# A change to a kernel

A Trainium2 kernel in raw Bass. Each change is traced through the code before it is run; then its result is given, and at the end why.

## The inputs

From the reference program:

~~~python
D_MODEL = 1024
BATCH = 1
SEQ = 2048
DEPTH = 2
DEC_BATCH = 8
DEC_SEQ = 8
PAST_LEN = 16384
PAGE_SIZE = 128
N_EVEN = (DEPTH + 1) // 2
N_ODD = DEPTH // 2
RET_HEADS = 4
RET_DK = 64
RET_DV = 128
RET_CHUNK = 64
RET_ROPE_BASE = 10000.0
RET_Q = RET_HEADS * RET_DK
RET_V = RET_HEADS * RET_DV
RWKV_HEADS = 8
RWKV_N = 64
RWKV_W = RWKV_HEADS * RWKV_N
RWKV_LORA_W = 64
RWKV_LORA_A = 64
RWKV_GN_EPS = 64e-5
SHIFT_W = 3 * RWKV_W + RWKV_LORA_W + RWKV_LORA_A
GDN_HEADS = 8
GDN_DK = 128
GDN_DV = 128
GDN_CONV = 4
GDN_CHUNK = 64
GDN_QK = GDN_HEADS * GDN_DK
GDN_VW = GDN_HEADS * GDN_DV
GDN_QKV = 2 * GDN_QK + GDN_VW
E_IN = 2 * RET_Q + 2 * RET_V + SHIFT_W + RWKV_W
E_MIX = RET_V + RWKV_W
O_IN = GDN_QKV + GDN_VW + 2 * GDN_HEADS
O_MIX = GDN_VW
NORM_EPS = 1e-6
L2_EPS = 1e-12
kernel_name = 'hybrid_retention_rwkv7_gdn_step'
~~~

The reference program's inputs, by name, type and shape:

~~~text
x_prompt: float32 [1, 2048, 1024]
x_sample: float32 [8, 8, 1024]
state_ret: float32 [1, 8, 4, 64, 128]
state_rwkv: float32 [1, 8, 8, 64, 64]
state_shift: float32 [1, 8, 1664]
state_gdn: float32 [1, 8, 8, 128, 128]
state_conv: float32 [1, 8, 3, 3072]
norm_e: float32 [1, 1024]
w_in_e: float32 [1, 1024, 3712]
rwkv_mu: float32 [1, 1664]
rwkv_w0: float32 [1, 512]
rwkv_w2: float32 [1, 64, 512]
rwkv_a0: float32 [1, 512]
rwkv_a2: float32 [1, 64, 512]
rwkv_kk: float32 [1, 512]
rwkv_ka: float32 [1, 512]
rwkv_rk: float32 [1, 8, 64]
rwkv_ln_w: float32 [1, 512]
rwkv_ln_b: float32 [1, 512]
ret_norm_w: float32 [1, 512]
w_out_e: float32 [1, 1024, 1024]
norm_o: float32 [1, 1024]
w_in_o: float32 [1, 1024, 4112]
gdn_conv_w: float32 [1, 4, 3072]
gdn_a_log: float32 [1, 8]
gdn_dt_bias: float32 [1, 8]
gdn_norm_w: float32 [1, 128]
w_out_o: float32 [1, 1024, 1024]
final_norm: float32 [1024]
~~~

## The kernel

This version passes the check below. Parts that the changes do not touch are left out, as marked.

~~~python
import concourse.bass as bass
import numpy as np
from concourse import mybir
from contextlib import ExitStack
F32 = mybir.dt.float32
F32R = mybir.dt.float32r
ALU = mybir.AluOpType
ACT = mybir.ActivationFunctionType
AXX = mybir.AxisListType.X
P = 128
D = 1024
KD = D // P
SEQ, DEC_B, DEC_T = 2048, 8, 8
# ... lines 14 to 23 stand in the diff
W = WH * WN
NSH = (3 * W + 128) // P
E_TOK = 2 * RH * RDK + 2 * RH * RDV + W
GH, GD = 8, 128
NQ = 3 * GH
GCONV = 4
HALO = GCONV - 1
# ... lines 31 to 37 stand in the diff
def end_phase(nc, sems):
# ... lines 39 to 63 stand in the diff
        def sb(n, shape):
# ... lines 65 to 107 stand in the diff
            nc.gpsimd.memset(eps[:], NORM_EPS)
            nc.gpsimd.memset(ident[:], 0.0)
# ... lines 110 to 326 stand in the diff
    return ap.unsqueeze(len(shape)).to_broadcast(shape + [n])
def bc1(ap, n):
    shape = list(ap.shape)
    return ap.unsqueeze(1).to_broadcast([shape[0], n] + shape[1:])
LEVELS = [1 << j for j in range(7)]
def seg_tables(seg):
    t = np.arange(P)
    same = (t[:, None] // seg) == (t[None, :] // seg)
    strict = (same & (t[:, None] < t[None, :])).astype(np.float32)
    incl = (same & (t[:, None] <= t[None, :])).astype(np.float32)
# ... lines 337 to 344 left out
        for half in range(2):
# ... lines 346 to 357 left out
def first_blocks(dve, nc, IL, TT, lev, done):
# ... lines 359 to 361 left out
    nc.vector.tensor_tensor(TT[:, :, 1, :], IL[:], bc1(lev[:, 0:P], 8), ALU.mult).then_inc(done, 1)
LT_COLS = 8 * P
Q = 32
# ... lines 365 to 376 left out
def rotary_table():
    half = RDK // 2
    step = np.arange(half, dtype=np.float32) * (np.float32(1.0) / np.float32(half - 1))
# ... lines 380 to 387 left out
def mix_even_phase(nc, t_in, out):
    ctx = ExitStack()
    sems = []
    with ctx:
        def sb(n, shape):
            return ctx.enter_context(nc.sbuf_tensor(f"me_{n}", shape, F32))
        def sem(n):
            return new_semaphore(nc, sems, f"me_{n}")
        tok = [sb(f"tok{j}", [P, E_TOK]) for j in range(2)]
        sh = [sb(f"sh{j}", [P, NSH, P + 1]) for j in range(2)]
        rot = [sb(f"rot{j}", [P, RDK]) for j in range(2)]
        x_sb = [sb(f"x{j}", [P, D]) for j in range(2)]
# ... lines 400 to 404 left out
        par = sb("par", [P, NSH + 5 * 4])
# ... lines 406 to 408 left out
        ident = lev[:, 7 * P:8 * P]
# ... lines 410 to 426 left out
        ks = sb("ks", [P, RH, RDK])
        att = sb("att", [P, RH, P])
        s_ret = sb("s_ret", [P, 2, 2, RDV])
        xs = sb("xs", [P, NSH, P])
# ... lines 431 to 458 left out
        last = sb("last", [P, NSH])
# ... lines 460 to 472 left out
        s_w = sem("output_weights_loaded")
        s_in = [sem(f"tile{j}_loaded") for j in range(2)]
        s_x = [sem(f"x{j}_loaded") for j in range(2)]
# ... lines 476 to 536 left out
        def _(sp):
            def load_in(j, row):
                for dst, src in ((sh[j][:], t_in["ch_e"][:, :, bass.ds(row + (FRONT - 1), P + 1)]),
                                 (tok[j][:], t_in["tok_e"][bass.ds(row, P), :]), (rot[j][:], t_in["rot"][bass.ds(row, P), :])):
                    sp.dma_start(dst, src).then_inc(s_in[j], 16)
            def load_x(j, row):
                sp.dma_start(x_sb[j][:], t_in["x"][bass.ds(row, P), :]).then_inc(s_x[j], 16)
            def store(t, row):
                t.wait("h_ready")
                sp.dma_start(out["h"][bass.ds(row, P), :], x_sb[t.half][:]).then_inc(E["h_stored"], 16)
            load_in(0, 0)
            for dst, src in ((tab, "tab_e"), (lev, "lev"), (pair, "pair"), (seqs, "seqs"), (par, "par_e"),
                             (rows, "rows_e"), (lora, "lora")):
                sp.dma_start(dst[:], t_in[src]).then_inc(s_c, 16)
# ... lines 551 to 553 left out
            sp.dma_start(w_out[:], t_in["w_out_e"]).then_inc(s_w, 16)
            def step(prev, row):
                for name in ("xs_ready", "gates_ready", "ret_delta_ready"):
                    prev.wait(name)
                load_in(prev.half, row + 2 * P)
                store(prev, row)
                sp.wait_ge(E["h_stored"], prev.n0 * 16)
                load_x(prev.half, row + 2 * P)
# ... lines 562 to 566 left out
            for name in ("xs_ready", "gates_ready", "ret_delta_ready"):
                sp.wait_ge(E[name], PT + 1)
            sp.wait_ge(s_p2c, 4 * PT)
            sp.wait_ge(s_setup2, 1)
            for dst, src in ((tab[:], "tab_s"), (shift_in[:], "shift_s_in"), (srw, "rwkv_s_in"), (sre[1], "ret_s_in1")):
                sp.dma_start(dst, t_in[src]).then_inc(s_smp, 16)
            store(fixed(sp, PT), (PT - 1) * P)
            for half in range(2):
                p0 = 64 * half
                sp.dma_start(out["ret_p"][p0:p0 + 64], s_ret[p0:p0 + 64, :, half, :]).then_inc(s_so, 16)
                sp.dma_start(out["rwkv_p"][p0:p0 + 64], s_wk[p0:p0 + 64, :, half, :]).then_inc(s_so, 16)
            sp.dma_start(out["shift_p"], last[:]).then_inc(s_so, 16)
            sp.wait_ge(E["h_stored"], 16 * PT)
            sp.dma_start(sre[0], t_in["ret_s_in0"]).then_inc(s_smp0, 16)
# ... lines 581 to 588 left out
            sp.wait_ge(E["h_stored"], 16 * NT)
        @block.gpsimd
        def _(pool):
            def mul(o, a, b):
                return nc.gpsimd.tensor_tensor(o, a, b, ALU.mult)
            def prep(t):
# ... lines 595 to 613 left out
                mul(ks[:], qk[:, 4:8, :], bc(T("kdec"), RDK)).then_inc(E["k_scaled"], 1)
# ... lines 615 to 620 left out
                mul(z[:], z[:], bc(par[:, 29:33], P)).then_inc(E["bonus_in"], 1)
# ... lines 622 to 633 left out
            def main(prev, t, nxt):
                if nxt:
                    prep(nxt)
                else:
                    nc.gpsimd.tensor_copy(last[:], sh[1][:, :, P]).then_inc(s_setup2, 1)
# ... lines 639 to 642 left out
            for n in ("rotated", "k_scaled", "q_scaled", "bonus_in", "ret_mixed"):
                pool.sem_inc(E[n], 1)
# ... lines 645 to 648 left out
            pool.wait_ge(s_in[0], (NT + 1) // 2 * N_IN)
# ... lines 650 to 659 left out
        def _(act):
            def A(o, i, f, **kw):
                return nc.scalar.activation(o, i, f, **kw)
            def turned_q_k(t):
# ... lines 664 to 666 left out
                A(qkT[:], heads(bk[0], P), ACT.Copy).then_inc(E["qkT_written"], 1)
            def inputs(t):
# ... lines 669 to 671 left out
                A(tw[64:P, :], xs[64:P, NSH - 1, :], ACT.Copy).then_inc(E["lora_in"], 1)
# ... lines 673 to 708 left out
            def squares(t):
# ... lines 710 to 779 left out
        def _(dve):
# ... lines 781 to 796 left out
            def shift(t):
# ... lines 798 to 805 left out
                last_row, row, new, flat = shift_of(t)
# ... lines 807 to 810 left out
            def shifted(t):
                last_row, row, new, flat = shift_of(t)
# ... lines 813 to 863 left out
            def ret_state(t):
                if not t.sample:
                    t.wait("ret_delta_ready")
                    for b in range(2):
                        for half in range(2):
                            p0 = 64 * half
# ... lines 870 to 877 left out
            def products(t):
                j = t.half
                if not t.sample:
                    t.wait("exps_ready")
                    tt(wk_flat, wk_flat, bc(emid[j][:], 2 * WN), M).then_inc(E["mid_scaled"], 1)
                t.before("y_ready")
                for k in range(4):
                    dve.wait_ge(s_p1, t.four + (k + 1))
                    two = bk[2 + k][:].rearrange("p (h w c) -> p h w c", h=2, w=2)
                    h0 = k // 2 * 4 + k % 2
                    for h in range(2):
                        a = h0 + 2 * h
                        stt(IL[:, a, :], two[:, h, 0, :], n2[j][:, a:a + 1], T("strict"), M, M)
                    tt(G2T[:, h0:h0 + 3:2, :], two[:, :, 1, :], bc1(T("incl"), 2), M).then_inc(s_p1c, 1)
                first_blocks(dve, nc, IL, TT, lev, E["first_T"])
                for k in range(4):
                    dve.wait_ge(s_p2, t.four + (k + 1))
                    h0 = k // 2 * 4 + k % 2
                    tt(MG[:, h0:h0 + 3:2].rearrange("p h w c -> p h (w c)"), heads(bk[(6, 7, 0, 1)[k]], 2 * P),
                       bc1(tab[:, 0:2 * P], 2), M).then_inc(s_p2c, 1)
                dve.drain()
# ... lines 899 to 1139 left out
            def product(t, banks, side, done):
                for k in range(0, 4, 2):
                    for b in (k, k + 1):
                        for h in range(2):
                            p0 = 64 * h
                            last_op = mm(bk[banks[k + h]][:, (b - k) * 256:(b - k + 1) * 256], BK[p0:p0 + 64, side, b, :],
                                         KR[t.half][p0:p0 + 64, b].rearrange("p w c -> p (w c)"))
                            if b > k:
                                last_op.then_inc(done, 1)
            def products(t):
                t.wait("n2_ready")
                t.wait("tok_written")
                t.before("wk_state_new")
                t.wait("o_copied")
                product(t, (2, 3, 4, 5), 0, s_p1)
                if not t.sample:
                    t.wait("ret_state_new")
                t.before("y_copied")
                t.before("u_scaled")
                product(t, (6, 7, 0, 1), 1, s_p2)
                t.wait("first_T")
                pe.wait_ge(s_p1c, t.four + 4)
                for h in range(WH):
                    last_op = turn(bk[2 + h // 4][:, h % 4 * P:(h % 4 + 1) * P], TT[:, h, 1, :])
                last_op.then_inc(E["first_turned"], 1)
                t.wait("T_written")
                pe.wait_ge(s_p2c, t.four + 4)
# ... lines 1167 to 1313 left out
    _, strict, incl = seg_tables(seg)
    same = (t[:, None] // seg == t[None, :] // seg).astype(np.float32)
    return np.concatenate([strict, incl, same - incl, same], 1)
def mix_odd_phase(nc, t_in, out):
    ctx = ExitStack()
    sems = []
    with ctx:
        def sb(n, shape):
            return ctx.enter_context(nc.sbuf_tensor(f"mo_{n}", shape, F32))
        def sem(n):
            return new_semaphore(nc, sems, f"mo_{n}")
        G, H = GH, GH
        CW = P + HALO
        tok = [sb(f"z{j}", [P, D]) for j in range(2)]
# ... lines 1328 to 1332 left out
        ident_sb = sb("ident", [P, P])
        ident = ident_sb[:]
# ... lines 1335 to 1338 left out
        fin = sb("fin", [P, D])
        alog = sb("alog", [P, 2 * H])
        eps = sb("eps", [P, 1])
# ... lines 1342 to 1364 left out
        R = sb("R", [P, H, GD])
        Wv = sb("Wv", [P, H, GD])
        Wd = sb("Wd", [P, H, GD])
        S = sb("S", [P, H, GD])
# ... lines 1369 to 1375 left out
        pieces = [cin1[:, k * D:(k + 1) * D] for k in range(3)] + [h_sb[1][:], tok[1][:]] + [sb("sg", [P, D])[:]] + [a[1][:].rearrange("p h c -> p (h c)") for a in (o1, tokK)]
# ... lines 1377 to 1394 left out
        s_w = sem("output_weights_loaded")
# ... lines 1396 to 1426 left out
        XB, YB = (7, 0), (1, 5)
# ... lines 1428 to 1485 left out
            def step(prev, conv, row):
                sp.wait_ge(s_conv, conv)
                load_in(prev.half, row + 2 * P)
                store(prev, row)
                sp.wait_ge(E["y_stored"], prev.n0 * 16)
                load_late(prev.half, row + 2 * P)
# ... lines 1492 to 1732 left out
        def _(dve):
# ... lines 1734 to 1750 left out
            def taps(t, k, which):
# ... lines 1752 to 1756 left out
                for tap in which:
                    for b in range(8 * k, 8 * k + 8):
                        src, dst = window(t, b, tap)
# ... lines 1760 to 1763 left out
            def silu(t, k):
                dve.wait_ge(s_th, t.three + (k + 1))
                part = c[:, 8 * k:8 * k + 8, :]
# ... lines 1767 to 1785 left out
            def products(t):
                s_ = scales[t.half]
                t.wait("decays_masked")
                for k in range(4):
                    dve.wait_ge(s_p, t.four + (k + 1))
                    two = bk[PB[k]][:].rearrange("p (h w c) -> p h w c", h=2, w=2)
                    tt(AT[:, 2 * k:2 * k + 2, :], two[:, :, 0, :], ED[:, 2 * k:2 * k + 2, :], M)
                    for h in range(2):
                        a = 2 * k + h
                        last_op = stt(IL[:, a, :], two[:, h, 1, :], s_.nbR2[:, a:a + 1], EDs[:, a, :], M, M)
                    last_op.then_inc(s_pc, 1)
                dve.drain()
                for g in range(4):
                    at = slice(g * Q, (g + 1) * Q)
                    tt(ILc[at], IL[at, :, at], bc1(blocks[at, 5, :], H), AD)
                dve.drain()
                tt(TA[:, :, 1, :], ILc[:], bc1(blocks[:, 0, :], H), M)
                dve.drain()
                nc.vector.transpose(TA[:, :, 0, :], TA[:, :, 1, :]).then_inc(E["first_T"], 1)
                if t.sample:
                    for q in range(2):
                        dve.wait_ge(s_ks, q + 1)
                        nc.vector.memset(gmq[:, 4 * q:4 * q + 4, :, NS:P], 0.0)
                        nc.vector.tensor_copy(gmq[:, 4 * q:4 * q + 4, :, 0:NS], bk[3 + q][:].rearrange("p (h w c) -> p h w c", h=4, w=2)).then_inc(s_ksc, 1)
                t.wait("ks_ready")
                t.wait("values_scaled")
                for h in range(H):
                    last_op = stt(R[:, h, :], bk[KB[h // 4]][:, h % 4 * P:(h % 4 + 1) * P], s_.negc[:, h:h + 1], tokV[:, h, :], M, AD)
                last_op.then_inc(E["rhs_ready"], 1)
# ... lines 1815 to 1827 left out
            def diagonals(t):
                for g in range(4):
                    at = slice(g * Q, (g + 1) * Q)
# ... lines 1831 to 1839 left out
            def gates(t):
                gf = gate[:].rearrange("p h c -> p (h c)")
                t.wait("gates_tanh")
                stt(gf, gf, 1.0, tok[t.half][:], AD, M).then_inc(E["gates_ready"], 1)
# ... lines 1844 to 1873 left out
            def final_norm(t):
# ... lines 1875 to 1878 left out
                stt(hj[:], hj[:], fs[:, 2:3], fin[:], M, M).then_inc(E["y_ready"], 1)
# ... lines 1880 to 1960 left out
            dve.sem_inc(s_pro, 1)
# ... lines 1962 to 1973 left out
            dve.sem_inc(s_pro, 1)
            for n in ("gs_ready", "gates_ready", "sums_read", "scales_ready", "first_T", "diagonals_copied", "rhs_ready", "w_ready", "wd_ready", "o_summed",
                      "state_new", "stats_ready", "mixed", "h_ready", "y_ready"):
                dve.sem_inc(E[n], 1)
            dve.wait_ge(s_pro, 6)
            dve.sem_inc(s_pro, 1)
# ... lines 1980 to 1996 left out
        def _(pe):
# ... lines 1998 to 2021 left out
            def products(t):
                t.wait("keys_written")
                t.wait("sums_read")
                t.before("o_summed")
                for k in range(4):
                    for h in (2 * k, 2 * k + 1):
                        last_op = mm(bk[PB[k]][:, h % 2 * 256:(h % 2 + 1) * 256], c[:, 8 + h, :], c[:, h:h + 9:8, :])
                    last_op.then_inc(s_p, 1)
                t.wait("values_written")
                if t.sample:
                    pe.wait_ge(s_smp, 16 * H)
                    for h in range(H):
                        for q in range(DEC_B):
                            o = bk[3 + h // 4][:, h % 4 * P:(h % 4 + 1) * P].rearrange("p (w c) -> p w c", w=2)
                            last_op = mm(o[:, :, 8 * q:8 * q + 8], sg[h][:, q, :], c[:, h:h + 9:8, 8 * q:8 * q + 8])
                        if h % 4 == 3:
                            last_op.then_inc(s_ks, 1)
                    pe.wait_ge(s_ksc, 2)
                else:
                    t.before("state_new")
                for which, base, name in ((1, KB, "ks_ready"), (0, QB, "qs_ready")):
                    for h in range(H):
                        o = bk[base[h // 4]][:, h % 4 * P:(h % 4 + 1) * P]
                        if t.sample:
                            last_op = mm(o, gmq[:, h, which, :], ident)
                        else:
                            last_op = mm(o, c[:, 8 * which + h, :], S[:, h, :])
                    last_op.then_inc(E[name], 1)
                t.wait("first_T")
                pe.wait_ge(s_pc, t.four + 4)
            def quarter(g):
                return slice(g * Q, (g + 1) * Q)
            def level_X(t, k, b):
                if b == 2 * Q:
                    t.wait("diagonals_copied")
                for q in range(2):
# ... lines 2058 to 2061 left out
                    pe.sem_inc(s_pass, 1)
                    for h in range(4 * q, 4 * q + 4):
                        e = h % 4
                        if b < Q:
                            for g in range(4):
                                at = quarter(g)
                                last_op = mm(bk[XB[q]][at, e * Q:(e + 1) * Q], ILc[at, h, :], TA[at, h, 0, :])
                        elif b == Q:
                            for g in (0, 2):
                                at, to = quarter(g), quarter(g + 1)
# ... lines 2072 to 2075 left out
            def level_T(t, k, b):
                for q in range(2):
                    pe.wait_ge(s_pxc[q], t.lv + (k + 1))
                    pe.sem_inc(s_pass, 1)
                    for h in range(4 * q, 4 * q + 4):
                        e = h % 4
                        if b < Q:
                            for g in range(4):
                                at = quarter(g)
                                mm(bk[YB[q]][at, e * 2 * Q:e * 2 * Q + Q], TA[at, h, 1, :], XA[at, h, :])
                            for g in range(4):
                                at = quarter(g)
                                last_op = mm(bk[YB[q]][at, e * 2 * Q + Q:(e + 1) * 2 * Q], XA[at, h, :], TA[at, h, 1, :])
                        elif b == Q:
                            cols = slice(e * Q, (e + 1) * Q)
# ... lines 2091 to 2101 left out
            def project(t, quarter):
                q, first = quarter // 2, quarter % 2 * (KD // 2)
                if quarter == 0:
                    t.wait("mixT_written")
                    pe.wait_ge(s_w, 16)
# ... lines 2107 to 2160 left out
            for n in ("diff_ready", "sums_ready", "keys_turned", "values_turned", "ks_ready", "qs_ready", "u_ready", "o_ready",
                      "state_delta_ready", "mix_turned", "projected"):
                pe.sem_inc(E[n], 1)
# ... lines 2164 to 2166 left out
            WP = PT * H
            gp_, gs_ = gall[:, 0:PT, 1, :], gall[:, PT, 1, :]
            for k, at in enumerate((P, 2 * P, 3 * P)):
                mm(bk[k][:, 0:WP], tp[:, at:at + P], gp_)
                mm(bk[k][:, WP:WP + H], tsm[:, at:at + P], gs_)
            last_op = mm(bk[3][:, 0:H * DEC_B], tp[:, 3 * P:4 * P], gseq[:].rearrange("p h q -> p (h q)"))
            last_op.then_inc(s_pro, 1)
            run(pe, prep, main, tail)
            for h in range(H):
                pe.wait_ge(s_m, h + 1)
                if h >= 2:
                    pe.wait_ge(s_mc, h - 1)
                for q in range(2):
                    values = Xq[h % 2][:, 4 * q:4 * q + 4, :].rearrange("p q v -> p (q v)")
# ... lines 2181 to 2201 stand in the diff
    def row(v):
        return np.broadcast_to(v[None], (P, v.shape[-1]))
    x = np.zeros((ROWS, D), np.float32)
    x[:SEQ] = a["x_prompt"][0]
    x[SEQ:SEQ + NS] = a["x_sample"].reshape(NS, D)
    we, wo = a["w_in_e"][0], a["w_in_o"][0]
    c0 = 2 * RH * RDK + 2 * RH * RDV
# ... lines 2209 to 2218 stand in the diff
        lora=np.concatenate([a["rwkv_w2"][0], a["rwkv_a2"][0]], 0),
        rwkv_s_in=a["state_rwkv"][0].transpose(1, 3, 0, 2).reshape(4, P, DEC_B, WN).transpose(1, 0, 2, 3),
        ret_s_in0=rs[0], ret_s_in1=rs[1],
        shift_s_in=a["state_shift"][0].reshape(DEC_B, NSH, P).transpose(2, 1, 0),
        cw=a["gdn_conv_w"][0].reshape(GCONV, NQ, P).transpose(2, 0, 1),
        gw=row(a["gdn_norm_w"][0]), alog=row(np.concatenate([a["gdn_a_log"][0], a["gdn_dt_bias"][0]])),
        conv_s_in=a["state_conv"][0].reshape(DEC_B, HALO, NQ, P).transpose(3, 2, 0, 1),
        gdn_s_in=a["state_gdn"][0].transpose(2, 1, 0, 3),
        tab_e=even_tables(P), tab_s=even_tables(DEC_T), tab_op=odd_tables(P), tab_os=odd_tables(DEC_T),
        lev=level_tables(), blocks=block_tables(), ident=np.eye(P, dtype=np.float32), pair=pair_table(), seqs=seq_table(), rot=rotary_table())
SCRATCH = dict(tok_e=(COLS, E_TOK), ch_e=(P, NSH, FRONT + COLS), tok_o=(COLS, O_TOK), ch_o=(P, NQ, FRONT + COLS), h=(ROWS, D))
OUTS = dict(y=(COLS, D), ret_p=(P, 2, RDV), rwkv_p=(P, 4, WN), shift_p=(P, NSH), gdn_p=(P, GH, GD), conv_p=(P, NQ, HALO),
            ret_s0=(P, DEC_B, RDV), ret_s1=(P, DEC_B, RDV), rwkv_s=(P, 4, DEC_B, WN), shift_s=(P, NSH, DEC_B),
            gdn_s=(P, GH, DEC_B, GD), conv_s=(P, NQ, DEC_B, HALO))
def kernel(**inputs):
# ... lines 2234 to 2237 left out
    t_in = {k[3:]: nc.dram_tensor(k, v.shape, F32, kind="ExternalInput").ap() for k, v in arrays.items()}
    t_in.update({k: nc.dram_tensor(f"scratch_{k}", s, F32, kind="Internal").ap() for k, s in SCRATCH.items()})
    out = {k: nc.dram_tensor(f"out_{k}", s, F32, kind="ExternalOutput").ap() for k, s in OUTS.items()}
# ... lines 2241 to 2256 left out
~~~

## The check

Each version is built for the chip and then run in the instruction-level simulator with its race detector on. The run must end, and the outputs must be finite and agree with the reference within bounds. A version can fail by a data race, a semaphore race, a deadlock, NaN or inf, wrong values, a read of memory that it has not written, or a refusal by the build. The simulator fills memory that was never written with NaN and refuses most reads of bytes that still belong to an earlier tile.

## Change 1, to the kernel above

~~~diff
--- before.py
+++ after.py
@@ -14,10 +14,8 @@
 NS = DEC_B * DEC_T
 PT = SEQ // P
 NT = PT + 1
-MAC = 2
-NM = PT // MAC
-ROWS = (NM + 1) * MAC * P
 COLS = NT * P
+ROWS = COLS
 NORM_EPS, L2_EPS, GN_EPS = 1e-6, 1e-12, 64e-5
 RH, RDK, RDV = 4, 64, 128
 WH, WN = 8, 64
@@ -31,7 +29,6 @@
 FRONT = 8
 O_TOK = GH * GD + 2 * GH
 PAST = 16384
-RAW = 3
 def new_semaphore(nc, sems, name):
     sems.append(nc.alloc_semaphore(name))
     return sems[-1]
@@ -39,25 +36,21 @@
     nc.all_engine_barrier()
     nc.clear_and_free_semaphores(sems)
     nc.all_engine_barrier()
-def split(nc, hi, lo, src):
-    nc.vector.tensor_copy(hi.bitcast(F32R), src)
-    nc.vector.drain()
-    return nc.vector.tensor_tensor(lo.bitcast(F32R), src, hi, ALU.subtract)
-def project_phase(nc, name, x, norm_row, w_in, tok_cols, ch_groups, tok_out, ch_out, first_block, zero_rows=None):
-    ch_blocks = sum(ch_groups)
-    cols = tok_cols + ch_blocks * P
-    wide = tok_cols // D * D
-    rest = tok_cols - wide
-    R = 2
-    N = MAC * P
-    def groups(subs):
-        out = [("tok", s, c) for c in range(0, wide, D) for s in range(subs)]
-        if rest:
-            out.append(("rest", subs, wide))
-        return out + [("ch", sum(ch_groups[:g]), n) for g, n in enumerate(ch_groups)]
-    G = len(groups(MAC))
-    USES = G // R
-    assert USES * R == G and N == 256
+U = 256
+XT = NT * P
+NCH = 5
+CHN = 424
+def units_of(tok_cols, ch_blocks):
+    n_tok = tok_cols // U
+    tok = [(i * (tok_cols // n_tok), tok_cols // n_tok) for i in range(n_tok)]
+    return tok, [(tok_cols + b * P, min(2, ch_blocks - b) * P) for b in range(0, ch_blocks, 2)]
+def project_phase(nc, name, x, norm_row, w_in, tok_cols, ch_blocks, tok_out, ch_out):
+    tok_units, ch_units = units_of(tok_cols, ch_blocks)
+    units = tok_units + ch_units
+    n_tok, n_units = len(tok_units), len(units)
+    UW = max(n for _, n in units)
+    HK = KD // 2
+    EARLY, BUFS, RAW, SLOTS, STAGES, XB = 2, 2, 3, 6, 4, 3
     ctx = ExitStack()
     sems = []
     with ctx:
@@ -65,43 +58,57 @@
             return ctx.enter_context(nc.sbuf_tensor(f"{name}_{n}", shape, F32))
         def sem(n):
             return new_semaphore(nc, sems, f"{name}_{n}")
-        w_hi = sb("w_hi", [P, KD, cols])
-        w_lo = sb("w_lo", [P, KD, cols])
-        raw = [sb(f"raw{j}", [P, KD // 2, 512]) for j in range(RAW)]
-        norm_sb = sb("norm", [P, KD])
+        xnT_hi = sb("xnT_hi", [P, KD, XT])
+        xnT_lo = sb("xnT_lo", [P, KD, XT])
+        w_hi = [sb(f"w_hi{j}", [P, KD, UW]) for j in range(BUFS)]
+        w_lo = [sb(f"w_lo{j}", [P, KD, UW]) for j in range(BUFS)]
+        raw = [sb(f"raw{j}", [P, HK, UW]) for j in range(RAW)]
+        norm_sb = sb("norm", [P, D])
         ident = sb("ident", [P, P])
         eps = sb("eps", [P, 1])
-        x_sb = sb("x", [P, D])
+        x_sb = [sb(f"x{j}", [P, D]) for j in range(XB)]
         squares = ctx.enter_context(nc.sbuf_tensor(f"{name}_squares", [P, D], mybir.dt.bfloat16))
-        stat = [sb(f"stat{j}", [P, 4]) for j in range(2)]
-        xnT = [[sb(f"xnT_{part}{j}", [P, KD, MAC * P]) for part in ("hi", "lo")] for j in range(2)]
-        zero = sb("zero", [P, NQ * FRONT])
-        stage = [sb(f"stage{j}", [P, 2, 512]) for j in range(R)]
-        slot = [ctx.enter_context(nc.psum_tensor(f"{name}_ps{j}", [P, 2, 512], F32)) for j in range(R)]
+        stat = [sb(f"stat{j}", [P, 4]) for j in range(XB)]
+        tail_cols = FRONT + COLS - (FRONT + NCH * CHN)
+        zero = sb("zero", [P, tail_cols])
+        stage = [sb(f"stage{j}", [P, CHN]) for j in range(STAGES)]
+        slot = [ctx.enter_context(nc.psum_tensor(f"{name}_ps{j}", [P, 512], F32)) for j in range(SLOTS)]
         turned = ctx.enter_context(nc.psum_tensor(f"{name}_turned", [P, KD, P], F32))
-        n_w = (cols + 511) // 512
-        pieces = [(c, k) for c in range(n_w) for k in (0, KD // 2)]
         s_w = [sem(f"raw{j}_loaded") for j in range(RAW)]
-        s_ws = sem("w_split")
-        s_hi = sem("first_weights_rounded")
+        s_wh = sem("weights_rounded")
+        s_ws = sem("weights_split")
         s_norm = sem("norm_loaded")
-        s_x = sem("x_loaded")
+        s_x = [sem(f"x{j}_loaded") for j in range(XB)]
         s_rt = sem("root_taken")
         s_xn = sem("xn_ready")
-        s_tr = sem("xn_transposed")
-        s_tc = sem("xnT_written")
-        s_full = [sem(f"slot{j}_full") for j in range(R)]
-        s_ca = [sem(f"slot{j}_copied_by_act") for j in range(R)]
-        s_cv = [sem(f"slot{j}_copied_by_dve") for j in range(R)]
-        s_st = [sem(f"slot{j}_stored") for j in range(R)]
+        s_tr = sem("xn_turned")
+        s_xh = sem("xn_rounded")
+        s_xs = sem("xn_split")
+        s_full = [sem(f"slots_full_for_{e}") for e in ("act", "dve")]
+        s_ev = [sem(f"slots_copied_by_{e}") for e in ("act", "dve")]
+        s_st = [sem(f"stage{j}_stored") for j in range(STAGES)]
         s_id = sem("ident_ready")
         s_zero = sem("zeros_ready")
         s_zst = sem("zeros_stored")
         block = ctx.enter_context(nc.Block())
-        early = 2 if wide else 1
-        def behind(s):
-            return (s + 1) * G // MAC - 2
-        n_zero = bool(ch_blocks) + (0 if zero_rows is None else (ROWS - NT * P) // P * (D // P))
+        def products():
+            for t in range(NT):
+                for u in range(EARLY):
+                    yield u, ("tok", t)
+            for u in range(EARLY, n_tok):
+                for t in range(NT):
+                    yield u, ("tok", t)
+            for u in range(n_tok, n_units):
+                for b in range(units[u][1] // P):
+                    for c in range(NCH):
+                        yield u, ("ch", b, c)
+        ORDER = list(enumerate(products()))
+        LAST_OF = {u: n for n, (u, _) in ORDER}
+        SPLIT_AT = {LAST_OF[u - BUFS] + 1: u for u in range(BUFS, n_units)}
+        def halves(u):
+            return [(half, slice(half * HK, half * HK + HK)) for half in range(2)]
+        def width(what, u):
+            return units[u][1] if what[0] == "tok" else CHN
         @block.gpsimd
         def _(pool):
             nc.gpsimd.memset(zero[:], 0.0).then_inc(s_zero, 1)
@@ -110,217 +117,158 @@
             pool.drain()
             nc.gpsimd.affine_select(out=ident[:], in_=ident[:], compare_op=ALU.not_equal, fill=1.0, base=0,
                                     pattern=[[-1, P]], channel_multiplier=1).then_inc(s_id, 1)
-            for n, (c, k) in enumerate(pieces):
-                if n >= RAW:
-                    pool.wait_ge(s_ws, n - RAW + 1)
-                a, b = c * 512, min(cols, c * 512 + 512)
-                pool.dma_start(raw[n % RAW][:, :, 0:b - a], w_in[:, k:k + KD // 2, a:b]).then_inc(s_w[n % RAW], 16)
+            for u, (c, n) in enumerate(units):
+                for half in range(2):
+                    r = 2 * u + half
+                    at = KD * c + half * HK * n
+                    if r >= RAW:
+                        pool.wait_ge(s_ws, r - RAW + 1)
+                    pool.dma_start(raw[r % RAW][:, :, 0:n],
+                                   w_in[:, at:at + HK * n].rearrange("p (k n) -> p k n", k=HK)).then_inc(s_w[r % RAW], 16)
         @block.sync
         def _(sp):
-            for j in range(R):
-                sp.sem_inc(s_st[j], 16)
-            for t in range(MAC):
-                if t:
-                    sp.wait_ge(s_tr, t + 1)
-                sp.dma_start(x_sb[:], x[t * P:(t + 1) * P, :]).then_inc(s_x, 16)
-                if t == 0:
-                    sp.dma_start(norm_sb[:], norm_row).then_inc(s_norm, 16)
+            def load_x(t):
+                sp.dma_start(x_sb[t % XB][:], x[t * P:(t + 1) * P, :]).then_inc(s_x[t % XB], 16)
+            load_x(0)
+            sp.dma_start(norm_sb[:], norm_row).then_inc(s_norm, 16)
+            for t in range(1, XB):
+                load_x(t)
             sp.wait_ge(s_zero, 1)
-            if ch_blocks:
-                sp.dma_start(ch_out[:, first_block:first_block + ch_blocks, 0:FRONT],
-                             zero[:, 0:ch_blocks * FRONT].rearrange("p (b o) -> p b o", o=FRONT)).then_inc(s_zst, 16)
-            if zero_rows is not None:
-                for r in range(NT * P, ROWS, P):
-                    for c in range(0, D, P):
-                        sp.dma_start(zero_rows[r:r + P, c:c + P], zero[:, 0:P]).then_inc(s_zst, 16)
-            def step(m, subs, next_subs):
-                for g, (kind, a, b) in enumerate(groups(subs)):
-                    for s in range(next_subs):
-                        if g == (0 if s == 0 else behind(s - 1) + 1):
-                            sp.wait_ge(s_tr, m * MAC + (MAC + s + 1))
-                            sp.dma_start(x_sb[:], x[bass.ds((m * MAC + (MAC + s)) * P, P), :]).then_inc(s_x, 16)
-                    j = g % R
-                    use = m * USES + (g // R + 2)
-                    sp.wait_ge(s_ca[j], use)
-                    sp.wait_ge(s_cv[j], use)
-                    if kind == "tok":
-                        sp.dma_start(tok_out[bass.ds((m * MAC + a) * P, P), b:b + D],
-                                     stage[j][:].rearrange("p a c -> p (a c)")).then_inc(s_st[j], 16)
-                    elif kind == "rest":
-                        sp.dma_start(tok_out[bass.ds(m * MAC * P, a * P), b:b + rest].rearrange("(s p) c -> p s c", p=P),
-                                     stage[j][:, 0, 0:a * rest].rearrange("p (s c) -> p s c", s=a)).then_inc(s_st[j], 16)
-                    else:
-                        sp.dma_start(ch_out[:, first_block + a:first_block + a + b, bass.ds(m * (MAC * P) + FRONT, subs * P)],
-                                     stage[j][:].rearrange("p a (b n) -> p (a b) n", n=N)[:, 0:b, 0:subs * P]).then_inc(s_st[j], 16)
-            with sp.Fori(0, NM // 2) as i:
-                for half in range(2):
-                    step(2 * i + half, MAC, MAC)
-            step(NM, 1, 0)
-            for j in range(R):
-                last = len(range(j, len(groups(1)), R))
-                sp.wait_ge(s_st[j], 16 * (NM * USES + last + 1))
+            n_zero = 0
+            for b in range(ch_blocks):
+                sp.dma_start(ch_out[:, b, 0:FRONT], zero[:, 0:FRONT]).then_inc(s_zst, 16)
+                sp.dma_start(ch_out[:, b, FRONT + NCH * CHN:], zero[:]).then_inc(s_zst, 16)
+                n_zero += 2
+            for n, (u, what) in ORDER:
+                if u == 0 and what[1] + XB < NT:
+                    sp.wait_ge(s_tr, what[1] + 1)
+                    load_x(what[1] + XB)
+                j = n % STAGES
+                sp.wait_ge(s_ev[n % 2], n // 2 + 1)
+                c, w = units[u][0], width(what, u)
+                if what[0] == "tok":
+                    dst = tok_out[what[1] * P:(what[1] + 1) * P, c:c + w]
+                else:
+                    b = (c - tok_cols) // P + what[1]
+                    dst = ch_out[:, b, FRONT + what[2] * CHN:FRONT + (what[2] + 1) * CHN]
+                sp.dma_start(dst, stage[j][:, 0:w]).then_inc(s_st[j], 16)
+            for j in range(STAGES):
+                sp.wait_ge(s_st[j], 16 * len(range(j, len(ORDER), STAGES)))
             if n_zero:
                 sp.wait_ge(s_zst, 16 * n_zero)
-        def copy_half(eng, copy, done, second, m, subs, g, what):
-            kind, a, b = what
-            j = g % R
-            use = m * USES + (g // R + 1)
-            eng.wait_ge(s_full[j], use)
-            eng.wait_ge(s_st[j], 16 * use)
-            if kind == "tok" or (kind == "ch" and b == 4):
-                src, dst = slot[j][:, second, :], stage[j][:, second, :]
-            else:
-                n = b * N if kind == "ch" else a * rest
-                p0 = second * (P // 2)
-                src, dst = slot[j][p0:p0 + P // 2, 0, 0:n], stage[j][p0:p0 + P // 2, 0, 0:n]
-            copy(dst, src).then_inc(done[j], 1)
-        def tile_behind(g, next_subs):
-            return next((s for s in range(next_subs) if behind(s) == g), None)
+        def evacuate(eng, copy, e, n, u, what):
+            j = n % STAGES
+            w = width(what, u)
+            eng.wait_ge(s_full[e], n // 2 + 1)
+            if n >= STAGES:
+                eng.wait_ge(s_st[j], 16 * (n // STAGES))
+            copy(stage[j][:, 0:w], slot[n % SLOTS][:, 0:w]).then_inc(s_ev[e], 1)
         @block.scalar
         def _(act):
-            def norm(m, s):
-                act.wait_ge(s_x, m * (16 * MAC) + 16 * (s + 1))
-                act.wait_ge(s_xn, m * MAC + (s + 1))
-                nc.scalar.activation(squares[:], x_sb[:], ACT.Square,
-                                     accum_out=stat[s % 2][:, 0:1])
+            def root(t):
+                s = stat[t % XB]
+                act.wait_ge(s_x[t % XB], 16 * (t // XB + 1))
+                if t >= XB:
+                    act.wait_ge(s_xn, t - XB + 1)
+                nc.scalar.activation(squares[:], x_sb[t % XB][:], ACT.Square, accum_out=s[:, 0:1])
                 act.drain()
-                nc.scalar.activation(stat[s % 2][:, 1:2], stat[s % 2][:, 0:1], ACT.Sqrt, scale=1.0 / D,
-                                     bias=eps[:]).then_inc(s_rt, 1)
-            def step(m, subs, next_subs):
-                for g, what in enumerate(groups(subs)):
-                    s = tile_behind(g, next_subs)
-                    if s is not None:
-                        norm(m + 1, s)
-                    copy_half(act, lambda o, i: nc.scalar.activation(o, i, ACT.Copy), s_ca, 0, m, subs, g, what)
-            for j in range(R):
-                act.sem_inc(s_ca[j], 1)
+                nc.scalar.activation(s[:, 1:2], s[:, 0:1], ACT.Sqrt, scale=1.0 / D, bias=eps[:]).then_inc(s_rt, 1)
+            def round_x(t):
+                act.wait_ge(s_tr, t + 1)
+                nc.scalar.activation(xnT_hi[:, :, t * P:(t + 1) * P].bitcast(F32R), turned[:], ACT.Copy).then_inc(s_xh, 1)
+            def round_weights(u):
+                if u >= BUFS:
+                    act.wait_ge(s_full[LAST_OF[u - BUFS] % 2], LAST_OF[u - BUFS] // 2 + 1)
+                for half, ks in halves(u):
+                    n = units[u][1]
+                    r = 2 * u + half
+                    act.wait_ge(s_w[r % RAW], 16 * (r // RAW + 1))
+                    nc.scalar.activation(w_hi[u % BUFS][:, ks, 0:n].bitcast(F32R), raw[r % RAW][:, :, 0:n],
+                                         ACT.Copy).then_inc(s_wh, 1)
             act.wait_ge(s_id, 1)
-            for s in range(MAC):
-                norm(0, s)
-                if s < early:
-                    act.wait_ge(s_norm, 16)
-                    for half in range(2):
-                        n = 2 * s + half
-                        act.wait_ge(s_w[n % RAW], 16 * (n // RAW + 1))
-                        a, b = s * 512, min(cols, s * 512 + 512)
-                        for k in range(KD // 2):
-                            q = half * (KD // 2) + k
-                            last_op = nc.scalar.activation(w_hi[:, q, a:b].bitcast(F32R), raw[n % RAW][:, k, 0:b - a],
-                                                           ACT.Copy, scale=norm_sb[:, q:q + 1])
-                        last_op.then_inc(s_hi, 1)
-            with act.Fori(0, NM // 2) as i:
-                for half in range(2):
-                    step(2 * i + half, MAC, MAC)
-            step(NM, 1, 0)
+            root(0)
+            round_weights(0)
+            round_x(0)
+            root(1)
+            round_weights(1)
+            for n, (u, what) in ORDER:
+                if u == 0 and what[1] + 1 < NT:
+                    round_x(what[1] + 1)
+                    if what[1] + 2 < NT:
+                        root(what[1] + 2)
+                if n in SPLIT_AT:
+                    round_weights(SPLIT_AT[n])
+                if n % 2 == 0:
+                    evacuate(act, lambda o, i: nc.scalar.activation(o, i, ACT.Copy), 0, n, u, what)
         @block.vector
         def _(dve):
-            def write_xnT(m, s, par):
-                dve.wait_ge(s_tr, m * MAC + (s + 2))
-                hi, lo = (part[:, :, s * P:(s + 1) * P] for part in xnT[par])
-                split(nc, hi, lo, turned[:]).then_inc(s_tc, 1)
-            def norm(m, s):
-                dve.wait_ge(s_rt, m * MAC + (s + 1))
-                nc.vector.reciprocal(stat[s % 2][:, 2:3], stat[s % 2][:, 1:2])
-                dve.drain()
-                nc.vector.tensor_scalar(x_sb[:], x_sb[:], stat[s % 2][:, 2:3], None, ALU.mult, ALU.bypass).then_inc(s_xn, 1)
-            def split_weights(c):
-                for half in range(2):
-                    n = 2 * c + half
-                    dve.wait_ge(s_w[n % RAW], 16 * (n // RAW + 1))
-                    a, b = c * 512, min(cols, c * 512 + 512)
-                    src = raw[n % RAW]
-                    if c < early:
-                        dve.wait_ge(s_hi, n + 1)
-                    else:
-                        for k in range(KD // 2):
-                            r = half * (KD // 2) + k
-                            nc.vector.tensor_scalar(w_hi[:, r, a:b].bitcast(F32R), src[:, k, 0:b - a], norm_sb[:, r:r + 1],
-                                                    None, ALU.mult, ALU.bypass)
-                        dve.drain()
-                    for k in range(KD // 2):
-                        r = half * (KD // 2) + k
-                        last_op = nc.vector.scalar_tensor_tensor(
-                            out=w_lo[:, r, a:b].bitcast(F32R), in0=src[:, k, 0:b - a], scalar=norm_sb[:, r:r + 1],
-                            in1=w_hi[:, r, a:b], op0=ALU.mult, op1=ALU.subtract)
-                    last_op.then_inc(s_ws, 1)
-            def step(m, par, subs, next_subs, split_from=None):
-                for g, what in enumerate(groups(subs)):
-                    s = tile_behind(g, next_subs)
-                    if s is not None:
-                        norm(m + 1, s)
-                    copy_half(dve, nc.vector.tensor_copy, s_cv, 1, m, subs, g, what)
-                    if split_from is not None and split_from + g < n_w:
-                        split_weights(split_from + g)
-                    if s is not None:
-                        write_xnT(m + 1, s, 1 - par)
-            dve.sem_inc(s_tc, 1)
-            dve.sem_inc(s_xn, 1)
-            for j in range(R):
-                dve.sem_inc(s_cv[j], 1)
+            def scale_x(t):
+                s, xt = stat[t % XB], x_sb[t % XB]
+                dve.wait_ge(s_rt, t + 1)
+                nc.vector.reciprocal(s[:, 2:3], s[:, 1:2])
+                dve.drain()
+                nc.vector.scalar_tensor_tensor(out=xt[:], in0=xt[:], scalar=s[:, 2:3], in1=norm_sb[:],
+                                               op0=ALU.mult, op1=ALU.mult).then_inc(s_xn, 1)
+            def split_x(t):
+                at = slice(t * P, (t + 1) * P)
+                dve.wait_ge(s_xh, t + 1)
+                nc.vector.tensor_tensor(xnT_lo[:, :, at].bitcast(F32R), turned[:], xnT_hi[:, :, at],
+                                        ALU.subtract).then_inc(s_xs, 1)
+            def split_weights(u):
+                for half, ks in halves(u):
+                    n = units[u][1]
+                    r = 2 * u + half
+                    dve.wait_ge(s_wh, r + 1)
+                    nc.vector.tensor_tensor(w_lo[u % BUFS][:, ks, 0:n].bitcast(F32R), raw[r % RAW][:, :, 0:n],
+                                            w_hi[u % BUFS][:, ks, 0:n], ALU.subtract).then_inc(s_ws, 1)
             dve.wait_ge(s_norm, 16)
-            for s in range(MAC):
-                norm(0, s)
-                write_xnT(0, s, 0)
-                if s < early:
-                    split_weights(s)
-            step(0, 0, MAC, MAC, early)
-            step(1, 1, MAC, MAC)
-            with dve.Fori(1, NM // 2) as i:
-                for half in range(2):
-                    step(2 * i + half, half, MAC, MAC)
-            step(NM, 0, 1, 0)
+            scale_x(0)
+            split_weights(0)
+            split_x(0)
+            scale_x(1)
+            split_weights(1)
+            for n, (u, what) in ORDER:
+                if u == 0 and what[1] + 1 < NT:
+                    split_x(what[1] + 1)
+                    if what[1] + 2 < NT:
+                        scale_x(what[1] + 2)
+                if n in SPLIT_AT:
+                    split_weights(SPLIT_AT[n])
+                if n % 2 == 1:
+                    evacuate(dve, nc.vector.tensor_copy, 1, n, u, what)
         @block.tensor
         def _(pe):
-            def transpose_tile(m, s):
-                t = m * MAC + (s + 1)
+            def transpose_tile(t):
                 pe.wait_ge(s_xn, t + 1)
-                pe.wait_ge(s_tc, t)
+                if t:
+                    pe.wait_ge(s_xs, t)
                 for k in range(KD):
-                    last = nc.tensor.transpose(turned[:, k, :], x_sb[:, k * P:(k + 1) * P], ident[:])
+                    last = nc.tensor.transpose(turned[:, k, :], x_sb[t % XB][:, k * P:(k + 1) * P], ident[:])
                 last.then_inc(s_tr, 1)
-            def product(out, x_of, w_of, c1, x_left):
-                pe.wait_ge(s_ws, 2 * ((c1 - 1) // 512 + 1))
-                for n, (xp, wp) in enumerate(((0, 0), (0, 1), (1, 0))):
+            def product(n, u, what):
+                out = slot[n % SLOTS][:, 0:width(what, u)]
+                if n >= SLOTS:
+                    pe.wait_ge(s_ev[n % 2], n // 2 + 1 - SLOTS // 2)
+                pe.wait_ge(s_ws, 2 * u + 2)
+                if what[0] == "tok":
+                    pe.wait_ge(s_xs, what[1] + 1)
+                for i, (xs, ws) in enumerate(((xnT_hi, w_hi), (xnT_hi, w_lo), (xnT_lo, w_hi))):
                     for k in range(KD):
-                        xs, ws = x_of(xp, k).bitcast(F32R), w_of(wp, k).bitcast(F32R)
-                        l, r = (xs, ws) if x_left else (ws, xs)
-                        last = nc.tensor.matmul(out, l, r, start=(n == 0 and k == 0), stop=(n == 2 and k == KD - 1))
-                return last
-            def step(m, par, subs, next_subs):
-                pe.wait_ge(s_tc, m * MAC + (MAC + 1))
-                x_parts, w_parts = xnT[par], (w_hi, w_lo)
-                for g, (kind, a, b) in enumerate(groups(subs)):
-                    j = g % R
-                    use = m * USES + (g // R + 1)
-                    pe.wait_ge(s_ca[j], use)
-                    pe.wait_ge(s_cv[j], use)
-                    if kind == "tok":
-                        for h in range(2):
-                            c = b + h * 512
-                            last = product(slot[j][:, h, :], lambda p, k: x_parts[p][:, k, a * P:(a + 1) * P],
-                                           lambda p, k: w_parts[p][:, k, c:c + 512], c + 512, True)
-                    elif kind == "rest":
-                        for s in range(a):
-                            last = product(slot[j][:, 0, s * rest:(s + 1) * rest],
-                                           lambda p, k: x_parts[p][:, k, s * P:(s + 1) * P],
-                                           lambda p, k: w_parts[p][:, k, b:b + rest], b + rest, True)
-                    else:
-                        for h in range(b):
-                            c = tok_cols + (a + h) * P
-                            last = product(slot[j][:, h // 2, h % 2 * N:(h % 2 + 1) * N], lambda p, k: x_parts[p][:, k, :],
-                                           lambda p, k: w_parts[p][:, k, c:c + P], c + P, False)
-                    last.then_inc(s_full[j], 1)
-                    s = tile_behind(g, next_subs)
-                    if s is not None:
-                        transpose_tile(m + 1, s)
-            pe.sem_inc(s_tr, 1)
+                        if what[0] == "tok":
+                            left = xs[:, k, what[1] * P:(what[1] + 1) * P]
+                            right = ws[u % BUFS][:, k, 0:units[u][1]]
+                        else:
+                            left = ws[u % BUFS][:, k, what[1] * P:(what[1] + 1) * P]
+                            right = xs[:, k, what[2] * CHN:(what[2] + 1) * CHN]
+                        last = nc.tensor.matmul(out, left.bitcast(F32R), right.bitcast(F32R),
+                                                start=(i == 0 and k == 0), stop=(i == 2 and k == KD - 1))
+                last.then_inc(s_full[n % 2], 1)
             pe.wait_ge(s_id, 1)
-            for s in range(MAC):
-                transpose_tile(0, s)
-            with pe.Fori(0, NM // 2) as i:
-                for half in range(2):
-                    step(2 * i + half, half, MAC, MAC)
-            step(NM, 0, 1, 0)
+            transpose_tile(0)
+            for n, (u, what) in ORDER:
+                if u == 0 and what[1] + 1 < NT:
+                    transpose_tile(what[1] + 1)
+                product(n, u, what)
     end_phase(nc, sems)
 def bc(ap, n):
     shape = list(ap.shape)
@@ -2181,21 +2129,16 @@
                     last_op = mm(bk[1 + q + 2 * (h % 2)][:], tokK[0][:, h, :], values)
                 last_op.then_inc(s_mu, 1)
     end_phase(nc, sems)
-def project_even(nc, x, norm, w, tok_out, ch_out, zero_rows):
-    project_phase(nc, "pe0", x, norm, w[:, :, 0:E_TOK], E_TOK, (), tok_out, ch_out, 0, zero_rows)
-    project_phase(nc, "pe1", x, norm, w[:, :, E_TOK:], 0, (1, 4, 4, 4), tok_out, ch_out, 0)
-def project_odd(nc, x, norm, w, tok_out, ch_out):
-    first = (4, 2, 2)
-    cut = O_TOK + sum(first) * P
-    project_phase(nc, "po0", x, norm, w[:, :, 0:cut], O_TOK, first, tok_out, ch_out, 0)
-    project_phase(nc, "po1", x, norm, w[:, :, cut:], 0, (4, 4, 4, 4), tok_out, ch_out, sum(first))
 def build(nc, t_in, out):
-    project_even(nc, t_in["x"], t_in["norm_e"], t_in["w_in_e"], t_in["tok_e"], t_in["ch_e"], t_in["h"])
+    project_phase(nc, "pe", t_in["x"], t_in["norm_e"], t_in["w_in_e"], E_TOK, NSH, t_in["tok_e"], t_in["ch_e"])
     mix_even_phase(nc, t_in, dict(out, h=t_in["h"]))
-    project_odd(nc, t_in["h"], t_in["norm_o"], t_in["w_in_o"], t_in["tok_o"], t_in["ch_o"])
+    project_phase(nc, "po", t_in["h"], t_in["norm_o"], t_in["w_in_o"], O_TOK, NQ, t_in["tok_o"], t_in["ch_o"])
     mix_odd_phase(nc, t_in, out)
 def k_major(w):
     return w.reshape(-1, P, w.shape[-1]).transpose(1, 0, 2)
+def unit_major(w, tok_cols):
+    tok, ch = units_of(tok_cols, (w.shape[1] - tok_cols) // P)
+    return np.concatenate([k_major(w[:, c:c + n]).reshape(P, -1) for c, n in tok + ch], 1)
 def host_layout(a):
     def per_channel(v):
         return v.reshape(-1, P).T
@@ -2209,10 +2152,10 @@
     rs = a["state_ret"][0].transpose(1, 2, 0, 3).reshape(2, P, DEC_B, RDV)
     return dict(
         x=x,
-        w_in_e=k_major(np.concatenate([we[:, :c0], we[:, c0 + NSH * P:], we[:, c0:c0 + NSH * P]], 1)),
-        w_in_o=k_major(np.concatenate([wo[:, NQ * P:], wo[:, :NQ * P]], 1)),
+        w_in_e=unit_major(np.concatenate([we[:, :c0], we[:, c0 + NSH * P:], we[:, c0:c0 + NSH * P]], 1), E_TOK),
+        w_in_o=unit_major(np.concatenate([wo[:, NQ * P:], wo[:, :NQ * P]], 1), O_TOK),
         w_out_e=k_major(a["w_out_e"][0]), w_out_o=k_major(a["w_out_o"][0]),
-        norm_e=per_channel(a["norm_e"][0]), norm_o=per_channel(a["norm_o"][0]), fin=row(a["final_norm"]),
+        norm_e=row(a["norm_e"][0]), norm_o=row(a["norm_o"][0]), fin=row(a["final_norm"]),
         par_e=np.concatenate([per_channel(a[n][0].reshape(-1)) for n in
                               ("rwkv_mu", "rwkv_w0", "rwkv_a0", "rwkv_ka", "rwkv_kk", "rwkv_rk")], 1),
         rows_e=row(np.concatenate([a["ret_norm_w"][0], a["rwkv_ln_w"][0], a["rwkv_ln_b"][0]])),
~~~

### Trace

1. Hunks in order.
 - Constants: `ROWS` 2304 → `COLS` = 17·128 = 2176. `MAC`, `NM` and the global `RAW` go.
 - `split` and the old phase signature go. `units_of`, `U`, `XT`, `NCH`, `CHN` arrive.
 - Buffers: whole-sequence `xnT_hi/lo`; double-buffered `w_hi/w_lo`; `raw`, `x_sb`, `stat` ×3; four `stage`; six `slot` tiles; `turned`; new semaphores; `ORDER`, `LAST_OF`, `SPLIT_AT`.
 - Queues: weights on pool; x, zeros and stores on sp; root, rounding and even evacuations on act; scaling, splitting and odd evacuations on dve; transposes and products on pe.
 - Host: `unit_major` weights, norm as a row, one projection per layer.

2. Shapes. Even: `E_TOK` = 512+1024+512 = 2048, so 8 token units of 256; `NSH` = 13, so six channel units of 256 and one of 128. Odd: `O_TOK` = 1040, n_tok = 4, units of 260 (4·260 = 1040); 24 blocks give 12 units of 256. Channel columns: 5·424 = 2120, which covers the 2048+64 = 2112 real rows. Zeros fill 0:8 and 2128:2184 (tail_cols = 2176−2120 = 56), so all of `ch_out` is written.

3. Does SBUF hold the odd phase, the larger one? Bytes per partition: xnT 2·8·2176·4 = 139264; weights 4·8·260·4 = 33280, sum 172544; raw 3·4·260·4 = 12480, 185024; norm 4096, 189120; ident 512, 189632; eps padded 32, 189664; x 12288, 201952; squares 2048, 204000; stat 96 padded, 204096; zero 224, 204320; stage 4·424·4 = 6784, 211104. The Trainium skill's SBUF page gives about 208 KiB usable on trn2, 212992 bytes. Some 1.8 KiB remain: tight but inside. PSUM: six 2 KiB slots plus `turned` at 4096 bytes is exactly 8 banks.

4. Do weight addresses agree? The device reads `at = KD*c + half*HK*n`; the host concatenates [P, KD·n] per unit in the same unit order, so unit c starts at KD·c and the second half at 4·n further. The rearrange with k=4 matches k-major. Agreement holds in both layers.

5. Raw ring. Pool waits `s_ws >= r-RAW+1`. r=3 needs 1, from `split_weights(0)` half 0, which needs `s_wh` 1 from act. Could the prologue knot? Act: root(0), round_weights(0), round_x(0), root(1), round_weights(1). Dve: scale_x(0), split_weights(0), split_x(0), scale_x(1), split_weights(1). Every wait points to an earlier item of the other list; pe transposes tile 0 after `s_xn` 1, which feeds round_x(0). It moves. A reload of raw follows dve's read, and dve's read follows act's through `s_wh`. Each `s_w[j]` has only one DMA in flight.

6. Weight buffers. Even ORDER interleaves u=0,1 over 17 tiles: `LAST_OF[0]` = 32, `LAST_OF[1]` = 33, so SPLIT_AT[33]=2, [34]=3, then LAST_OF[2]=50 gives [51]=4. At 33 act waits `s_full[0] >= 17`, product 32 complete, then writes w_hi[0]. Dve writes w_lo[0] only after `s_wh >= 5`, hence after product 32. Product 34 needs `s_ws >= 6`, given by dve's split at 33, before its evacuation 33. At 34 act waits `s_full[1] >= 17` (product 33) and raw r=6,7, needing s_ws 4 and 5; both come. Since matmuls complete in program order, as the TensorE page states, the last increment covers all readers of the buffer. Last trip: the final unit's split sits after LAST_OF two units earlier, still inside ORDER.

7. Slots and stages. Product n waits `s_ev[n%2] >= n//2-2`; evacuation n−6 has the same parity and makes the count (n−6)//2+1 = n//2−2. n=6 → 1, n=7 → 1, n=100 → 48: exact. Evacuation n waits `16*(n//4)` on its stage: n=4 → 16, n=200 → 800. The store waits `s_ev >= n//2+1`. The final sp wait counts every store of a stage. One store per stage semaphore can be outstanding.

8. `turned`: pe transposes tile t after `s_xs >= t`. Dve's split read of t−1 came after act's rounding read through `s_xh`. So act, dve and pe never meet in those two banks. Evacuation banks alternate by n%6, and each read is fenced by `s_full` and `s_ev`.

9. x ring. `load_x(t+3)` follows `s_tr >= t+1`; that transpose follows the scale, which follows the square. Root t+2 at step t waits `s_xn >= t`, meaning scale t−1 is done, so its stat slot is free. Is there a cycle at t=0? Sp needs s_tr 1 (prologue) and loads tile 3; pe transposes tile 1 after scale_x(1); act rounds 1, roots 2; dve splits 1, scales 2; pe then does product 0. No cycle. Middle, t=8: root(10) needs tile 10, loaded at sp's step 7, behind stores up to (1,6), all earlier evacuations. Last, t=16: the guards skip transposes and roots.

10. Same-engine hazards. Dve's reciprocal to scalar operand has `dve.drain()`; act's accumulator to Sqrt has `act.drain()`, which also orders repeated writes of `squares`. The in-place scale overlaps exactly and has two SBUF inputs plus a pointer scalar, all at partition 0. The split subtraction reads only one PSUM tensor. Ident and eps precede `s_id`; act and pe both wait on it.

11. Do channel products see all of xnT? They carry no `s_xs` wait, but pe passed `s_xs >= 17` at (u=0,t=16). Matmul widths 256, 260 and 424 fit 512. Each group opens its own bank with start. Operands are written through the F32R bitcast by act and dve.

12. `ROWS` shrink: `load_x` in the mix phase uses the same row as `load_in`, whose token tensor already has only COLS rows, so bounds follow. The removed zero rows covered only 2176 to 2304, which nothing reads now. Channel columns 2120 to 2176 are zeros; they lie after the 64 sample rows. The mix code handling padding is left out, but even-phase padding came from zero rows, already zero.

13. Values: norm weight multiplies x by feature instead of w by row, algebraically equal; hi·hi + hi·lo + lo·hi keeps the split accuracy.

14. Weighing: no fault was found. The riskiest accesses are act's overwrite of `w_hi`, closed by `act.wait_ge(s_full[LAST_OF[u - BUFS] % 2], LAST_OF[u - BUFS] // 2 + 1)`, and the tight SBUF sum at 211104 bytes. The forecast is that the version passes; the residual risk is space or padding behaviour in the unprinted lines.

Verdict before the run: it passes the check (chance of passing: 84 in 100).

### Result

The version passed the check. It also gave the right result on a Trainium2 chip.

## Why change 1 passed

A near version failed with a data race:

~~~text
RaceCondition: Single-core race (core 0)
WRITE(pe_w_hi1) without proper synchronization with prior op READ(pe_w_hi1) which is PE instruction #945, but this WRITE is only synchronized with PE instructions through #928.
Prior Instruction I-2617 :  PE Matmult out=[dt.float32@pe_ps3_set:[[512, 128], [1, 256]]] in=[dt.float32r@pe_w_hi1_set:[[2048, 128], [1, 256]], dt.float32r@pe_xnT_lo_set+2048:[[17408, 128], [1, 128]]] start_tensor_calc=False stop_tensor_calc=False tile_size=(128, 128) tile_position=(0, 0) 
[cut]
~~~

From that version to this one:

~~~diff
--- before.py
+++ after.py
@@ -78,5 +78,4 @@
         s_wh = sem("weights_rounded")
         s_ws = sem("weights_split")
-        s_unit = sem("unit_done")
         s_norm = sem("norm_loaded")
         s_x = [sem(f"x{j}_loaded") for j in range(XB)]
@@ -180,5 +179,5 @@
             def round_weights(u):
                 if u >= BUFS:
-                    act.wait_ge(s_unit, u - BUFS + 1)
+                    act.wait_ge(s_full[LAST_OF[u - BUFS] % 2], LAST_OF[u - BUFS] // 2 + 1)
                 for half, ks in halves(u):
                     n = units[u][1]
@@ -265,6 +264,4 @@
                                                 start=(i == 0 and k == 0), stop=(i == 2 and k == KD - 1))
                 last.then_inc(s_full[n % 2], 1)
-                if n == LAST_OF[u]:
-                    pe.sem_inc(s_unit, 1)
             pe.wait_ge(s_id, 1)
             transpose_tile(0)
~~~

The easiest place to break is the reuse of a weight buffer: ScalarE rewrites `w_hi[u % BUFS]` two units later, while TensorE may still be reading it. The guard is `act.wait_ge(s_full[LAST_OF[u - BUFS] % 2], LAST_OF[u - BUFS] // 2 + 1)`. It counts increments that `last.then_inc(s_full[n % 2], 1)` attaches to the matmuls themselves. For u=3, `LAST_OF[1]` is 33, so the wait is `s_full[1] >= 17`, which is product 33's last matmul.

The near version waited on `s_unit`, raised by a separate `pe.sem_inc(s_unit, 1)` after that matmul. The Trainium skill's PSUM page states the rule: a sequencer instruction waits only for earlier instructions to be dispatched, while an increment attached to the engine instruction fires on completion.

The message fits. `pe_ps3` is 33 % 6 = 3, and `xnT_lo` at +2048 is tile 16, so #945 belongs to product 33, in its third group at k=0. That is the 17th of 24 matmuls, and 945 − 17 = 928: the known synchronization likely ends with product 32, which ScalarE had already awaited before evacuating it. The racing write is likely `round_weights(3)`; the writer's own line is cut. That version on a chip: not run.

The trace in hindsight. Step 6 decided it: "At 34 act waits `s_full[1] >= 17` (product 33)" is the very access the near version lost, and it rests on matmul completion order as the TensorE page gives it. The recounts agree: 211104 bytes against about 208 KiB, `LAST_OF` 32, 33 and 50, and slot waits 1, 1 and 48. The result settles the narrow space margin in step 3 and the padding doubt in step 12, which rested partly on left-out mix code. The trace did not say why an attached increment differs from a separate `sem_inc`, though its reason covers the risk.

To carry over. When a change makes another engine overwrite a matmul's operand buffer, check that it waits, directly or through another engine, on an increment made by the last reading matmul itself, a later matmul or a drain, with the right parity and count, and not just on a separate sequencer increment with no covering wait or drain before it.
